# A change to a kernel

A Trainium2 kernel in raw Bass for eight cores. Each change is traced through the code before it is run; then its result is given, and at the end why.

## The inputs

From the reference program:

~~~python
D_MODEL = 1024
BATCH = 8
SEQ = 2048
DEPTH = 1
DEC_BATCH = 128
DEC_SEQ = 8
PAST_LEN = 16384
PAGE_SIZE = 128
D_MIX = D_MODEL
D_REC = D_MIX // 2
D_CONV = D_MIX - D_REC
H_REC = 4
DK = D_REC // H_REC
DV = D_REC // H_REC
CONV_W = 3
D_FF = 4 * D_MODEL
CHUNK = 64
N_MOD = 6
N_IN = 4 * D_REC + 3 * D_CONV
SPLITS = (D_REC, 2 * D_REC, 3 * D_REC, 4 * D_REC,
          4 * D_REC + D_CONV, 4 * D_REC + 2 * D_CONV)
EPS = 1e-6
kernel_name = "hymba_hgrn2_shortconv_adaln_step"
def setup_inputs(seed: int = 0) -> dict:
    key = jax.random.key(seed)
    ks = jax.random.split(key, 16)
    f32 = jnp.float32
    nrm = lambda k, shp, s: jax.random.normal(k, shp, f32) * s
    return {
        "x_prompt": nrm(ks[0], (BATCH, SEQ, D_MODEL), 1.0),
        "x_sample": nrm(ks[1], (DEC_BATCH, DEC_SEQ, D_MODEL), 1.0),
        "state_rec": nrm(ks[2], (DEPTH, DEC_BATCH, H_REC, DK, DV), 1.0),
        "state_conv": nrm(ks[3], (DEPTH, DEC_BATCH, CONV_W - 1, D_CONV), 1.0),
        "c_prompt": nrm(ks[4], (BATCH, D_MODEL), 1.0),
        "c_sample": nrm(ks[5], (DEC_BATCH, D_MODEL), 1.0),
        "lower_bounds": nrm(ks[6], (DEPTH + 1, D_REC), 0.1),
        "w_ada": nrm(ks[7], (DEPTH, D_MODEL, N_MOD * D_MODEL), 0.5 * D_MODEL ** -0.5),
        "b_ada": nrm(ks[8], (DEPTH, N_MOD * D_MODEL), 0.02),
        "w_in": nrm(ks[9], (DEPTH, D_MODEL, N_IN), D_MODEL ** -0.5),
        "w_conv": nrm(ks[10], (DEPTH, CONV_W, D_CONV), CONV_W ** -0.5),
        "g_onorm": 1.0 + nrm(ks[11], (DEPTH, D_REC), 0.02),
        "w_out": nrm(ks[12], (DEPTH, D_MIX, D_MODEL), D_MIX ** -0.5),
        "w_up": nrm(ks[13], (DEPTH, D_MODEL, D_FF), D_MODEL ** -0.5),
        "w_down": nrm(ks[14], (DEPTH, D_FF, D_MODEL), D_FF ** -0.5),
        "g_final": 1.0 + nrm(ks[15], (D_MODEL,), 0.02),
    }
~~~

## The kernel

This version passes the check below. Parts that the changes do not touch are left out, as marked.

~~~python
import heapq
import math
from contextlib import ExitStack
import numpy as np
import concourse.bass as bass
import concourse.mybir as mybir
from concourse.ap import AP
from concourse.bass_utils import run_bass_kernel_spmd
F32 = mybir.dt.float32
BF16 = mybir.dt.bfloat16
ALU = mybir.AluOpType
AF = mybir.ActivationFunctionType
EPS = 1e-6
NCORES = 8
CR8, NCF = 4, 20
# ... lines 16 to 22 stand in the diff
        self.r = []
# ... lines 24 to 29 stand in the diff
class Prog:
    DMA_BW = 330.0
# ... lines 32 to 37 stand in the diff
    BANKS = ["B%d" % i for i in range(8)]
    CAPS = {"G": (2, 4), "M": (1, 2), "N": (0, 1), "U": (2, 3), "O": (1, 2), "D": (0, 1), "P": (0, 2), "X": (0, 8), "Y": (0, 1)}
    FIFO = "PXUN"
    def __init__(self, nc):
        self.nc = nc
        self.ops = []
        self.bufs = {}
# ... lines 45 to 48 left out
        self.vb_of = {}
    def bank(self, cls):
        k = len(self.tenants)
        name = "%s~%d" % (cls, k)
        self.bufs[name] = Buf(name)
        self.tenants.append((cls, name))
        self.vb_of[name] = k
        return k, name
    def buf(self, name, rng=None, group=None):
# ... lines 58 to 60 left out
    def b(self, name):
        x = self.bufs.get(name)
        if x is None:
            x = self.bufs[name] = Buf(name)
        return x
    def overlaps(self, x):
        if x.ov is None:
            x.ov = []
            if x.rng is not None:
                for y in self.bufs.values():
                    if y is not x and y.rng is not None and y.rng[0] < x.rng[1] and x.rng[0] < y.rng[1]:
                        if x.group is None or x.group != y.group:
                            x.ov.append(y)
        return x.ov
    def op(self, eng, fn, r=(), w=(), cost=100.0, dma=None, prio=None):
        o = Op()
        o.eng, o.fn, o.cost, o.dma = eng, fn, cost, dma
# ... lines 78 to 99 stand in the diff
            if len(self.swdge) >= self.SWDGE_DEPTH:
# ... lines 101 to 117 stand in the diff
        ops = self.ops
        succ = [[] for _ in ops]
        for o in ops:
            o.nleft = len(o.preds)
            o.est = 0.0
            for d, raw in o.preds:
                succ[d.idx].append(o)
# ... lines 125 to 129 left out
        ev = []
        left = [0] * len(self.tenants)
        members = [[] for _ in self.tenants]
        for o in ops:
            for v in o.vbs:
# ... lines 135 to 142 left out
        def room(o):
            for v in o.vbs:
                if home[v] is None:
# ... lines 146 to 148 left out
                    spare = len(idle) - sum(max(0, min(lo - count[k], len(turn[k]))) for k, (lo, hi) in self.CAPS.items() if k != c)
# ... lines 150 to 175 left out
        def advance(to):
            while S["tq"] < to - 1e-9:
# ... lines 178 to 185 left out
                for k in r:
                    if queue[k][0][1] <= 1e-6:
                        o, _ = queue[k].pop(0)
# ... lines 189 to 205 left out
        def start(e, now):
# ... lines 207 to 223 left out
            if o is None:
                return
            settle(o)
            order[e].append(o)
            c = o.cost if o.dma is None else {"pool": 600.0, "sp": 400.0, "act": 80.0}[e]
            if e == "pe":
                c = pe_cost(now, c)
            busy[e] = True
            push(now + c, "free", o)
        def finish(o, now):
            for v in o.vbs:
                left[v] -= 1
                if left[v] == 0:
                    push(now + self.LAT[o.eng] + self.PE_SLACK, "bank", v)
            for q in succ[o.idx]:
                if q.dma is not None and q.eng == "pool" and o.dma is None:
                    x = now + self.LAT[o.eng] + self.POOL_SLACK
# ... lines 241 to 247 stand in the diff
                q.nleft -= 1
                if q.nleft == 0:
                    heapq.heappush(late[q.eng], (q.est, q.idx, q))
                    push(max(q.est, now), "ready", q)
        for o in ops:
            if o.nleft == 0:
                heapq.heappush(late[o.eng], (0.0, o.idx, o))
# ... lines 255 to 257 left out
        while True:
            nf = next_fluid()
            if not ev and nf is None:
                break
            if not ev or (nf is not None and nf < ev[0][0]):
                advance(nf + 1e-9)
                continue
            t, _, kind, o = heapq.heappop(ev)
# ... lines 266 to 292 left out
    def emit(self, plan):
# ... lines 294 to 306 left out
        while len(emitted) < total:
            moved = False
            for e in ENGS:
                while ptr[e] < len(order[e]):
# ... lines 311 to 315 left out
                    for d, raw in sorted(o.preds, key=lambda x: -pos[x[0].idx]):
                        if d.chan is not None:
                            key, val = d.chan, d.chn
                        else:
                            if d.eng == e and o.chan is None and e == "pe":
                                continue
                            key, val = d.eng, pos[d.idx] + 1
# ... lines 323 to 348 left out
        with ExitStack() as es:
# ... lines 350 to 360 left out
            def run(e, h):
                for o in order[e]:
                    for key, (val, d) in need_of[o.idx].items():
                        if d.chan is not None:
                            h.wait_ge(csem[key], val * 16)
                        else:
                            h.wait_ge(esem[key], d.cnt)
# ... lines 368 to 376 left out
            def _(t):
                run("pe", t)
            @block.scalar
            def _(t):
                run("act", t)
            @block.vector
            def _(t):
                run("dve", t)
            @block.gpsimd
            def _(t):
                run("pool", t)
            @block.sync
            def _(t):
# ... lines 390 to 397 left out
def assemble(plan):
# ... lines 399 to 414 left out
    P = Prog(nc)
    es = ExitStack()
    es.enter_context(nc.allow_non_contiguous_dma(reason="small one-time strided vector loads / state rows"))
    def mm(specs, r, w, prio=None):
        specs = list(specs)
        def fn(e):
            ins = None
            for (o_, l_, r_, st, sp_) in specs:
                ins = e.matmul(o_, lhsT=l_, rhs=r_, start=st, stop=sp_, skip_group_check=True)
            return ins
        c = sum(max(nfree(s[2]) * 0.4167 + 2.5, 25.0) for s in specs)
        return P.op("pe", fn, r, w, c, prio=prio)
# ... lines 427 to 434 left out
    def act(out, in_, func, r, w, scale=None, bias=None, accum=None, prio=None):
        kw = {}
        c = 70.0 + nfree(in_) * 0.84
        if scale is not None:
            kw["scale"] = scale
            c += 0 if isinstance(scale, float) else 93
        if bias is not None:
            kw["bias"] = bias
            c += 0 if isinstance(bias, float) else 93
        if accum is not None:
            kw["accum_out"] = accum
            c += 93
        return P.op("act", lambda e: e.activation(out=out, in_=in_, func=func, **kw), r, w, c, prio=prio)
# ... lines 448 to 450 left out
    def tt(eng, out, in0, in1, op, r, w, prio=None, mode=1.0):
        return P.op(eng, lambda e: e.tensor_tensor(out=out, in0=in0, in1=in1, op=op), r, w, vec_cost(eng, out, mode), prio=prio)
    def ts(eng, out, in0, s1, s2, op0, op1, r, w, prio=None, mode=2.0):
        if op1 is None:
            f = lambda e: e.tensor_scalar(out=out, in0=in0, scalar1=s1, scalar2=None, op0=op0)
        else:
            f = lambda e: e.tensor_scalar(out=out, in0=in0, scalar1=s1, scalar2=s2, op0=op0, op1=op1)
        return P.op(eng, f, r, w, vec_cost(eng, out, mode), prio=prio)
    def stt(out, in0, scalar, in1, op0, op1, r, w, prio=None):
        return P.op("dve", lambda e: e.scalar_tensor_tensor(out=out, in0=in0, scalar=scalar, in1=in1, op0=op0, op1=op1),
                    r, w, vec_cost("dve", out, 1.0) + 45.0, prio=prio)
# ... lines 462 to 464 left out
    def copy(eng, out, in_, r, w, prio=None):
        if eng == "act":
            return act(out, in_, AF.Copy, r, w, prio=prio)
        return P.op(eng, lambda e: e.tensor_copy(out=out, in_=in_), r, w, vec_cost(eng, out, 1.0), prio=prio)
    def memset(eng, ap, val, w):
        return P.op(eng, lambda e: e.memset(ap, val), [], w, 200.0)
    def dma(eng, out, in_, r, w, nbytes, prio=None, after=()):
# ... lines 472 to 488 left out
    def one(name, shape, dt=F32, offset=None):
        t, rg = place(name, shape, dt, offset)
        P.buf(name, rg)
# ... lines 492 to 494 left out
    class Ring:
        def __init__(self, name, n, shape, dt=F32, offset=None):
            self.t, self.names, self.i = [], [], 0
            for k in range(n):
                t, rg = place("%s%d" % (name, k), shape, dt, offset)
                if offset is not None:
                    offset = rg[1]
                P.buf("%s%d" % (name, k), rg)
                self.t.append(t)
                self.names.append("%s%d" % (name, k))
            self.end = rg[1]
        def take(self):
            k = self.i % len(self.t)
            self.i += 1
            return self.t[k], self.names[k]
    win, win_n = [], []
    for j in range(7):
        t, rg = place("win%d" % j, [128, 8, 512], BF16)
        P.buf("win%d" % j, rg); win.append(t); win_n.append("win%d" % j)
    wout, wout_n = [], []
    for j in range(2):
        t, rg = place("wout%d" % j, [128, 8, 512], BF16)
        P.buf("wout%d" % j, rg); wout.append(t); wout_n.append("wout%d" % j)
    a0 = at["p"]
    hT = [one("hT%d" % i, [128, 8, 256], BF16) for i in range(2)]
    hT.append(one("hT2", [128, 8, 256], BF16, offset=8 * 8192))
# ... lines 521 to 525 left out
    sgR = Ring("sg", 4, [128, 512])
# ... lines 527 to 540 left out
    ucar = one("ucar", [128, 4, 32]); uco = one("uco", [128, 4, 32])
# ... lines 542 to 544 left out
    lbv = one("lbv", [128, 4]); oml = one("oml", [128, 4]); lnoml = one("lnoml", [128, 4])
    vecT = one("vecT", [128, 72]); scT = one("scT", [128, 8, 17], BF16)
    at["p"] = max(at["p"], a0 + 7 * 8192)
    ada0R = Ring("adaf", 4, [128, 8, 512], BF16, offset=k0)
    uT, _ = place("uT", [128, 32, 384], BF16, offset=a0)
# ... lines 550 to 555 left out
    nT = [one("nT%d" % i, [128, 8, 256], BF16, offset=u0 + 4096 * i) for i in range(2)]
# ... lines 557 to 578 left out
    h2T, _ = place("h2T", [128, 8, 384], BF16, offset=w0 + 6 * 2048)
# ... lines 580 to 586 left out
    h2T0, _ = place("h2T0", [128, 3, 8, 128], BF16, offset=xG + 4096)
# ... lines 588 to 598 left out
    gfin_b = one("gfin_b", [128, 1024])
    md0 = at["p"]
    modT = one("modT", [128, 32, 17])
# ... lines 602 to 610 left out
    wcT = vecT[:, 56:68].rearrange("p (j c) -> p j c", c=4); gon = vecT[:, 68:72]
# ... lines 612 to 615 left out
        def take(self):
            k, n = P.bank(self.cls)
            return PSB[plan[0][k] if plan else "B0"], n
    GA, MR, NR, UR, OR, DR, PR, GB, YB = (Banks(c) for c in "GMNUODPXY")
# ... lines 620 to 635 left out
    def load_dn(j, after=()):
# ... lines 637 to 643 left out
    for c0, n in ((CS64, 64), (CS8, 8)):
# ... lines 645 to 658 left out
    def mod_block(bi, first, j0, out_j0):
        if first:
            mod_bank[0] = DR.take()
        bank, bn = mod_bank[0]
        t, n = ada_slot[bi]
        c0 = 0 if first else 68
        for cj in range(4):
            col = c0 + cj * 17
            mm([(bank[:, col:col + 17], t[:, k, cj * 128:(cj + 1) * 128], scT[:, k, :], k == 0, k == 7) for k in range(8)],
               [n, "scT"], [bn])
        if not first:
            tt("dve", modT[:, out_j0:out_j0 + 8, :], bank[:, 0:136].rearrange("p (a b) -> p a b", b=17),
               badaT[:, j0:j0 + 8].unsqueeze(2).to_broadcast([128, 8, 17]), ALU.add, [bn, "vecT"], ["modT%d" % (out_j0 // 8)])
            if out_j0 in (8, 24):
                ts("dve", modT[:, out_j0:out_j0 + 8, :], modT[:, out_j0:out_j0 + 8, :], 1.0, None, ALU.add, None, ["modT%d" % (out_j0 // 8)], ["modT%d" % (out_j0 // 8)])
    def gate_half(bi, g, half, gt, gt_n):
        t, n = ada_slot[bi]
# ... lines 676 to 682 stand in the diff
        dma("sp", gt[0:17, :], src.partition_broadcast(17), [], [gt_n], 17 * 4096, after=after)
        for half in range(2):
            gate_half((4 if g == 0 else 10) + half, g, half, gt, gt_n)
        dma("sp", gate_d[:, g * 1024:(g + 1) * 1024], gt[0:17, :], [gt_n], ["gated%d" % g], 17 * 4096)
    def gates_wide(sample):
        G, gn = (Gs, "Gs") if sample else (Gp, "Gp")
        if sample:
            w_, exn = WF.take()
            ex = w_[:].bitcast(BF16).rearrange("p (k t) -> p k t", k=8)
            for k in range(8):
                copy("pool", ex[:, k, :].rearrange("p (s t) -> p s t", t=8), scT[:, k, 1:17].unsqueeze(2).to_broadcast([128, 16, 8]), ["scT"], [exn])
        for half in range(2):
            t, n = ada_slot[4 + half]
            bank, bn = DR.take()
            specs = []
            for k in range(8):
                lhs = ex[:, k, :] if sample else scT[:, k, 0:1].to_broadcast([128, 128])
# ... lines 700 to 706 stand in the diff
        copy("dve", selb[0:4, :], cF[0:4, 2:4], ["cF"], ["selb"])
        copy("dve", bgr[0:4, :], b_[0:4, :], [bn], ["bgr"])
        tt("dve", c_[0:4, :], b_[0:4, :], bgr[0:4, :], ALU.subtract, [bn, "bgr"], [cn])
        ts("dve", b_[0:4, :], bgr[0:4, :], cF[0:4, 0:1], None, ALU.mult, None, ["bgr", "cF", cn], [bn])
        stt(bgr[0:4, :], c_[0:4, :], cF[0:4, 1:2], b_[0:4, :], ALU.mult, ALU.add, [cn, bn, "cF"], ["bgr"])
    def load_gates(g, sample=True, prompt=True):
        gd = gate_d[:, g * 1024:(g + 1) * 1024]
# ... lines 714 to 717 left out
    def rstd(src, src_n, junk, junk_n):
        s_, sn = stR.take()
        act(junk, src, AF.Square, [src_n], [junk_n, sn], accum=s_[:])
        act(s_[:], s_[:], AF.Ln, [sn], [sn], scale=1.0 / 1024, bias=EPS)
        act(s_[:], s_[:], AF.Exp, [sn], [sn], scale=-0.5)
        return s_, sn
    def fetch(src_d, rdeps, ring=None, eng="act"):
        x, xn = (ring or xnR).take()
        dma(eng, x[:], src_d, rdeps, [xn], 128 * 4096)
        return x, xn
    def normed(src_d, rdeps, buf=None):
        x, xn = buf or fetch(src_d, rdeps)
        nb, nbn = NBR.take()
        nbv = nb[:].bitcast(BF16)
        s_, sn = rstd(x[:], xn, nbv, nbn)
        ts("dve", nbv, x[:], s_[:], None, ALU.mult, None, [xn, sn], [nbn])
        return nbv, nbn
    def sample_mod(nbv, nbn, dst, dst_n, c0, j_sh, j_sc, spare=None):
        M, Mn = NR.take()
# ... lines 737 to 750 stand in the diff
        hcnt[0] += 1
        if kind == "s":
            nbv, nbn = normed(xs_d[:, :], [])
            sample_mod(nbv, nbn, h, hn, 0, 0, 8)
            return h, hn
        nbs = [normed(None, None, fetch(xp_d[(ti * 2 + b) * 128:(ti * 2 + b + 1) * 128, :], [], None, eng)) for b in range(2)]
        for jh in range(2):
            M, Mn = NR.take()
            Mb = M[:, :].bitcast(BF16)
            for b in range(2):
                tr([(Mb[:, j * 256 + b * 128:j * 256 + (b + 1) * 128], nbs[b][0][:, (jh * 4 + j) * 128:(jh * 4 + j + 1) * 128], ident)
                    for j in range(4)], [nbs[b][1], "cB"], [Mn])
# ... lines 763 to 769 stand in the diff
    def norm_first(ti):
        hi = (0, 2, 1)[ti]
        hcnt[0] += 1
        nbs = [normed(None, None, x) for x in xs_first[ti]]
        for jh in range(2):
            M, Mn = NR.take()
            Mb = M[:, :].bitcast(BF16)
# ... lines 777 to 783 stand in the diff
    def mod_first(ti, shift):
        h, hn = hs[ti]
# ... lines 786 to 794 stand in the diff
        tt("dve", shl[:, :, 1:2], v, shl[:, :, 0:1], ALU.subtract, ["modT0", "shl"], ["shl"])
        bank, bn = DR.take()
        for hd in range(4):
            mm([(bank[:, hd * 2:hd * 2 + 2], win[1][:, k, hd * 128:(hd + 1) * 128], shl[:, k, :], k == 0, k == 7) for k in range(8)],
               [win_n[1], "shl"], [bn])
        copy("dve", cfe[:], bank[:, 0:8], [bn], ["cfe"])
        c3 = cfe[:].rearrange("p (h a) -> p h a", a=2)
        tt("dve", c3[:, :, 0:1], c3[:, :, 0:1], c3[:, :, 1:2], ALU.add, ["cfe"], ["cfe"])
        act(ecf[:], c3[:, :, 0:1].rearrange("p h a -> p (h a)"), AF.Exp, ["cfe"], ["ecf"], scale=-1.0)
    state = {"T": None, "dec": None, "uc": None, "mixi": 0}
    def proj(h, hn, blk, heads, TT):
        bank, bn = GA.take()
        for i, hd in enumerate(heads):
            mm([(bank[:, i * TT:(i + 1) * TT], win[blk][:, k, hd * 128:(hd + 1) * 128], h[:, k, 0:TT], k == 0, k == 7) for k in range(8)],
               [win_n[blk], hn], [bn])
        return bank, bn
    def mixer_tile(kind, ti, last, h, hn, xblk, mark=()):
        TT = 256 if kind == "p" else 128
        NB = TT // 128
        C = 64 if kind == "p" else 8
        NCH = TT // C
        NCB = 128 // C
        NH = 512 // TT
# ... lines 818 to 820 left out
        dec, dec_n = (decR if kind == "p" else decS).take()
        qd, nk, Eg = {}, {}, {}
        third = kind == "p" and ti == 2
        first = kind == "p" and ti < 2
        As = []
        for g, heads in enumerate(groups):
            bank, bn = proj(h, hn, 1, heads, TT)
            A_, an = (A2R if third else WF).take()
            act(A_[:], bank[:, :], AF.Exp, [bn], [an], scale=-1.0)
            As.append((A_, an))
            if first:
                continue
            act(A_[:], A_[:], AF.Ln, [an], [an], bias=1.0)
        if first:
            yield "A"
        for g, heads in enumerate(groups):
            A_, an = As[g]
# ... lines 838 to 859 stand in the diff
            bank, bn = GA.take()
            mm([(bank[:, :], h[:, k, b * 128:(b + 1) * 128], win[2][:, k, :], k == 0, k == 7) for k in range(8)], [win_n[2], hn], [bn])
            v_, vn = (vt2R if third else vtR if kind == "p" else vOR).take()
            copy("dve" if first else "act", v_[:], bank[:, :], [bn], [vn])
            vt.append((v_, vn))
        yield "V"
        for g, heads in enumerate(groups):
            bank, bn = proj(h, hn, 0, heads, TT)
            q_, qn = (qd2R if third else qdR).take()
            tt("dve", q_[:], bank[:, :], Eg[g][0][:], ALU.mult, [bn, Eg[g][1]], [qn])
            qd[g] = (q_, qn)
        def hv(d, hd, a, b):
            g, i = hd // NH, hd % NH
            return d[g][0][:, i * TT + a:i * TT + b]
# ... lines 874 to 876 left out
        sg = {}
        for g, heads in enumerate(groups):
            bank, bn = proj(h, hn, 3, heads, TT)
            A_, an = WF.take()
            act(A_[:], bank[:, :], AF.Exp, [bn], [an], scale=-1.0)
            act(A_[:], A_[:], AF.Ln, [an], [an], bias=1.0)
            act(A_[:], A_[:], AF.Exp, [an], [an], scale=-1.0)
# ... lines 884 to 890 stand in the diff
        state["mixi"] += 1
        mx = mix[mi]
        mxn = ["mix%d_%d" % (mi, j) for j in range(8)]
        for b in range(NB):
            t0 = b * 128
            v_, vn = vt[b]
            M, Mn = MR.take()
            Mb = M[:, :].bitcast(BF16)
            tr([(Mb[:, hd * 128:(hd + 1) * 128], hv(nk, hd, t0, t0 + 128), ident) for hd in range(4)], dn(nk) + ["cB"], [Mn])
            k_, kn = (ktR if kind == "p" else kOR).take()
            copy("act", k_[:], Mb[:, 0:512], [Mn], [kn])
            M, Mn = MR.take()
            mm([(M[:, hd * 128:(hd + 1) * 128], hv(nk, hd, t0, t0 + 128), hv(qd, hd, t0, t0 + 128), True, True) for hd in range(4)],
               dn(nk) + dn(qd), [Mn])
            sm, smn = smR.take()
            tt("dve", sm[:].rearrange("p (h t) -> p h t", t=128), M[:, :].rearrange("p (h t) -> p h t", t=128),
               nmask.unsqueeze(1).to_broadcast([128, 4, 128]), ALU.mult, [Mn, "cBm"], [smn])
# ... lines 908 to 916 left out
            if kind == "p":
                for ci in range(NCB):
# ... lines 919 to 925 left out
                    else:
# ... lines 927 to 930 left out
                        copy("act", Sb[:], S_[:], [ssn], [sbn])
                        inter(ci, Sb, sbn)
                        tt("dve", Tn_[:], S_[:], U[:, :], ALU.subtract, [ssn, Un], [tnn])
                    state["T"] = (Tn_, tnn, dec, dec_n, c)
# ... lines 935 to 941 left out
            act(sq[:], O[:, :], AF.Square, [On], [sqn])
            M, Mn = MR.take()
            mm([(M[:, :], onesb, sq[:], True, True)], [sqn, "cB"], [Mn])
            R_, rn = WT.take()
            act(R_[:], M[:, :], AF.Ln, [Mn], [rn], bias=128.0 * EPS)
            act(R_[:], R_[:], AF.Exp, [rn], [rn], scale=-0.5)
            tt("dve", R_[:], O[:, :], R_[:], ALU.mult, [On, rn], [rn])
# ... lines 949 to 955 stand in the diff
        css, ys = [], []
        for g, ccs in enumerate(groups):
            bC, nC = proj(h, hn, 5, ccs, TT)
            cs, csn = ER.take()
            copy("act", cs[:], bC[:, :], [nC], [csn])
            css.append((cs, csn))
        yield "C"
        for g, ccs in enumerate(groups):
            cs, csn = css[g]
            bH, nH = proj(h, hn, 6, ccs, TT)
            ub, ubn = ubR.take()
            y, yn = WF.take()
            ys.append((y, yn))
# ... lines 969 to 985 stand in the diff
                        ub, ubn = ubR.take()
# ... lines 987 to 999 stand in the diff
        for g, ccs in enumerate(groups):
            y, yn = ys[g]
            bB, nB = proj(h, hn, 4, ccs, TT)
            tt("dve", mx[:, 4 + ccs[0]:4 + ccs[0] + NH, 0:TT], bB[:, :].rearrange("p (c t) -> p c t", t=TT),
               y[:].rearrange("p (c t) -> p c t", t=TT), ALU.mult, [nB, yn], [mxn[4 + cc] for cc in ccs])
        yield "B"
        if last or kind == "s":
            if kind == "p":
                dma("sp", convp_d[:, :, :], uc[:, :, :], [ucn], ["convop"], 4096)
            else:
                dma("sp", convs_d[:, :, :], uco[:], ["uco"], ["convos"], 65536)
        if last:
            Tp, tpn, dp, dpn, cp = state["T"]
            y, yn = SbF
            tt("pool", y[:].rearrange("p (h v) -> p h v", v=128), Tp[:].rearrange("p (h v) -> p h v", v=128),
               dp[:, :, cp:cp + 1].to_broadcast([128, 4, 128]), ALU.mult, [tpn, dpn], [yn])
            dma("sp", recp_d[:, :], y[:], [yn], ["recp"], 262144)
        G, gn = (Gp, "Gp") if kind == "p" else (Gs, "Gs")
        for b in range(NB):
            xr, xrn = xrR.take()
            src = xp_d[(ti * 2 + b) * 128:(ti * 2 + b + 1) * 128, :] if kind == "p" else xs_d[:, :]
# ... lines 1021 to 1031 stand in the diff
    def norm2(blocks, h2T, pre, s0=0, got=()):
        for i, blk in enumerate(blocks):
            s = s0 + i
            x = got[i] if i < len(got) else fetch2(blk)
            nbv, nbn = normed(None, None, x)
            dst = h2T0[:, s, :, :] if pre == "h2T0_" else h2T[:, :, s * 128:(s + 1) * 128]
            if blk == SAMPLE:
                sample_mod(nbv, nbn, dst, pre + "%d" % s, 0, 16, 24, x)
                continue
            M, Mn = NR.take()
            Mb = M[:, :].bitcast(BF16)
# ... lines 1043 to 1049 stand in the diff
            bank, bn = GB.take()
            if pre == "h2T0_":
                o3, rhs = bank[:, 0:N].rearrange("p (s t) -> p s t", t=128), lambda k: h2T0[:, :, k, :]
            else:
                o3, rhs = bank[:, 0:N], lambda k: h2T[:, k, 0:N]
            mm([(o3, wup[fc // 4][:, k, (fc % 4) * 128:(fc % 4 + 1) * 128], rhs(k), k == 0, k == 7) for k in range(8)],
               [wup_n[fc // 4]] + [pre + "%d" % s for s in range(len(blocks))], [bn])
            if pre == "h2T0_":
                act(bank[:, 0:N], bank[:, 0:N], AF.Relu, [bn], [bn])
                act(uT[:, fc, 0:N], bank[:, 0:N], AF.Square, [bn], ["uT%d" % fc])
                continue
            W, Wn = WB.take()
            act(W[:, 0:N], bank[:, 0:N], AF.Relu, [bn], [Wn])
            tt("dve", uT[:, fc, 0:N], W[:, 0:N], bank[:, 0:N], ALU.mult, [Wn, bn], ["uT%d" % fc])
            if states and fc % 8 == 4:
                state_step(states.pop(0))
    def state_step(ci):
# ... lines 1067 to 1071 left out
        mm([(U[:, hd * 128:(hd + 1) * 128], kmS[:, hd * 128:(hd + 1) * 128], vS[:, hd * 128:(hd + 1) * 128], True, True)
            for hd in range(4)], ["kmS", "vS"], [Un])
        tt("dve", S[:], S[:], U[:, :], ALU.subtract, [Sn, Un], [Sn])
        tt("pool", v3(S), v3(S), decS.t[0][:, :, ci:ci + 1].to_broadcast([128, 4, 128]), ALU.mult, [Sn, "decs0"], [Sn])
        dma("sp", recs_d[ci], S[:], [Sn], ["recs%d" % ci], 262144)
    def down(blocks, first):
        banks = {}
        xr = {}
        for s, blk in enumerate(blocks):
            xr[s] = xrR.take()
            dma("sp", xr[s][0][:], x1_d[blk], ["x1_%d" % blk], [xr[s][1]], 128 * 4096)
        def part(s, dh, a):
            bank, bn = banks[(s, dh)]
            mm([(bank[:, :], uT[:, a * 8 + k, s * 128:(s + 1) * 128], wdn[dh * 4 + a][:, k, :], a == 0 and k == 0, a == 3 and k == 7)
                for k in range(8)], ["uT%d" % (a * 8 + k) for k in range(8)] + [wdn_n[dh * 4 + a]], [bn])
        def evac(s, dh):
            bank, bn = banks[(s, dh)]
            G, gn = (Gs, "Gs") if blocks[s] == SAMPLE else (Gp, "Gp")
            W, Wn = WB.take()
# ... lines 1091 to 1097 stand in the diff
            s_, sn = rstd(x[:], xn, W[:].bitcast(BF16), Wn)
            stt(x[:], x[:], s_[:], gfin_b[:], ALU.mult, ALU.mult, [xn, sn, "gfin_b"], [xn])
            blk = blocks[s]
            dst = ys_d[:, :] if blk == SAMPLE else yp_d[blk * 128:(blk + 1) * 128, :]
            dma("sp", dst, x[:], [xn], ["y%d" % blk], 128 * 4096)
        def finish(s):
            x, xn = xr[s]
            sums = []
            pieces = [(0, 512, "pool"), (512, 768, "dve"), (768, 1024, "dve")]
            for c0, c1, eng in pieces:
                bank, bn = GB.take()
                dh, h0 = c0 // 512, c0 % 512
                for a in range(4):
                    mm([(bank[:, 0:c1 - c0], uT[:, a * 8 + k, s * 128:(s + 1) * 128], wdn[dh * 4 + a][:, k, h0:h0 + c1 - c0],
                         a == 0 and k == 0, a == 3 and k == 7) for k in range(8)],
# ... lines 1113 to 1124 stand in the diff
            act(s_[:], s_[:], AF.Ln, [sn, an], [sn], scale=1.0 / 1024, bias=a_[:])
            act(s_[:], s_[:], AF.Exp, [sn], [sn], scale=-0.5)
# ... lines 1127 to 1136 stand in the diff
            for dh in range(2):
                for s in range(len(blocks)):
                    banks[(s, dh)] = GB.take()
                for a in range(4):
                    for s in range(len(blocks)):
                        part(s, dh, a)
                for s in range(len(blocks)):
                    evac(s, dh)
            for s in range(len(blocks)):
                final(s)
        else:
            for s in range(len(blocks)):
# ... lines 1149 to 1151 left out
                for dh in range(2):
                    banks[(s, dh)] = GB.take()
# ... lines 1154 to 1161 left out
    SAMPLE = 16
# ... lines 1163 to 1167 left out
    def gen(n_):
        kind, ti = tiles[n_]
# ... lines 1170 to 1200 left out
    steps((0, 1, 2), "G")
    late.append([o for o in P.ops if o.eng == "pe"][-1])
# ... lines 1203 to 1214 left out
        for _ in g_:
# ... lines 1216 to 1247 left out
    WB = WT = View(wall[2:6])
# ... lines 1249 to 1269 left out
def _consts():
    cf = np.zeros((128, NCF), np.float32)
    p = np.arange(128)
    s_, t_ = p[:, None], p[None, :]
# ... lines 1274 to 1285 left out
def kernel(x_prompt, x_sample, state_rec, state_conv, c_prompt, c_sample, lower_bounds, w_ada, b_ada,
# ... lines 1287 to 1302 left out
    for c in range(NCORES):
# ... lines 1304 to 1308 left out
        cc = np.concatenate([c_prompt[c:c + 1], c_sample[16 * c:16 * (c + 1)]], axis=0)
# ... lines 1310 to 1321 left out
~~~

## The check

Each version is built for the chip and then run in the instruction-level simulator with its race detector on. The run must end, and the outputs must be finite and agree with the reference within bounds. A version can fail by a data race, a semaphore race, a deadlock, NaN or inf, wrong values, a read of memory that it has not written, or a refusal by the build. The simulator fills memory that was never written with NaN and refuses most reads of bytes that still belong to an earlier tile. The race detector takes semaphore waits and drains, with what follows from them, as order. Queue order serves between TensorE's matmuls and transposes, except in the row-tile case below; on another engine it does not order a compute instruction's write after an earlier compute instruction's read, whatever the distance. It also counts as data races, when nothing orders them, two engines on one PSUM bank and 32-partition quadrant, reads included; two matmuls from different row tiles of one tiling mode into one bank and quadrant; and two Pool instructions in which different Q7 cores both read or both write the same 16 partitions, the cores being counted from each operand's start partition. A wait on an engine's compute instruction covers its earlier compute instructions. Most reads of SBUF or PSUM bytes last written under another tensor's name are refused, padding included.

## Change 1, to the kernel above

~~~diff
--- before.py
+++ after.py
@@ -16,7 +16,7 @@
 CI, CM64, CM8, NCD, CO, CS64, CS8, NCB_ = 0, 128, 256, 384, 384, 512, 1024, 1536
 ENGS = ["pe", "act", "dve", "pool", "sp"]
 class Buf:
-    __slots__ = ("name", "w", "r", "rng", "group", "ov", "dram")
+    __slots__ = ("name", "w", "r", "rng", "group", "ov", "dram", "sub")
     def __init__(self, name, rng=None, group=None):
         self.name = name
         self.w = None
@@ -24,6 +24,9 @@
         self.rng = rng
         self.group = group
         self.ov = None
+        self.sub = {}
+    def all(self):
+        return [self.w] + self.r + [o for w, r in self.sub.values() for o in [w] + r]
 class Op:
     __slots__ = ("eng", "fn", "chan", "chn", "cost", "dma", "prio", "idx", "preds", "succ", "nleft", "est", "end",
                  "signal", "cnt", "snap", "wn", "vbs", "__dict__")
@@ -32,6 +35,7 @@
     HW_SHARE = 0.15
     SWDGE_DEPTH = 6
     LAT = {"pe": 200.0, "act": 180.0, "dve": 180.0, "pool": 200.0, "sp": 60.0}
+    OWN = 190.0
     PE_SLACK = 300.0
     DMA_SLACK = 4000.0
     POOL_SLACK = 3000.0
@@ -78,22 +82,33 @@
         o.idx = len(self.ops)
         o.prio = self.base + o.idx if prio is None else prio
         o.signal = False
-        reads = [self.b(x) for x in r]
-        writes = [self.b(x) for x in w]
+        reads = [(self.b(x.split("#")[0]), x.partition("#")[2]) for x in r]
+        writes = [(self.b(x.split("#")[0]), x.partition("#")[2]) for x in w]
         preds = {}
         def add(d, raw):
             if d is None or d is o:
                 return
             preds[d.idx] = preds.get(d.idx, False) or raw
-        for x in reads:
-            add(x.w, True)
-        for x in writes:
-            for y in [x] + self.overlaps(x):
-                add(y.w, False)
-                for q in y.r:
-                    add(q, False)
+        for x, s in reads:
+            if s:
+                add(x.sub[s][0] if s in x.sub and x.sub[s][0] is not None else x.w, True)
+            else:
+                add(x.w, True)
+                for p, _ in x.sub.values():
+                    add(p, True)
+        for x, s in writes:
+            if s:
+                p, q = x.sub.get(s, (None, []))
+                for d in [x.w, p] + x.r + q:
+                    add(d, False)
+            else:
+                for d in x.all():
+                    add(d, False)
+            for y in self.overlaps(x):
+                for d in y.all():
+                    add(d, False)
         o.preds = [(self.ops[i], raw) for i, raw in preds.items()]
-        o.vbs = sorted({self.vb_of[x.name] for x in reads + writes if x.name in self.vb_of})
+        o.vbs = sorted({self.vb_of[x.name] for x, _ in reads + writes if x.name in self.vb_of})
         o.wn = w[0] if w else "-"
         o.chan = None
         if dma is not None and eng == "pool":
@@ -101,17 +116,22 @@
                 o.preds.append((self.swdge[-self.SWDGE_DEPTH], True))
             self.swdge.append(o)
         if dma is not None:
-            key = eng + ((":in:" + writes[0].name) if (writes and (writes[0].rng is not None or not reads)) else (":out:" + reads[0].name))
+            key = eng + ((":in:" + writes[0][0].name) if (writes and (writes[0][0].rng is not None or not reads)) else (":out:" + reads[0][0].name))
             o.chan = key
             self.chans.setdefault(key, 0)
             self.chans[key] += 1
             o.chn = self.chans[key]
-        for x in writes:
-            x.w = o
-            x.r = []
-        for x in reads:
-            if x not in writes:
-                x.r.append(o)
+        for x, s in writes:
+            if s:
+                x.sub[s] = (o, [])
+            else:
+                x.w, x.r, x.sub = o, [], {}
+        for x, s in reads:
+            if (x, s) not in writes and (x, "") not in writes:
+                if s:
+                    x.sub.setdefault(s, (None, []))[1].append(o)
+                else:
+                    x.r.append(o)
         self.ops.append(o)
         return o
     def schedule(self):
@@ -241,7 +261,7 @@
                 elif o.dma is not None:
                     x = now + (0.0 if q.eng == "sp" else self.DMA_SLACK)
                 elif q.eng == o.eng:
-                    x = now + (60.0 if q.eng != "pe" else 0.0)
+                    x = now + (self.OWN if q.eng != "pe" else 0.0)
                 else:
                     x = now + self.LAT[o.eng] + (self.PE_SLACK if q.eng == "pe" else 0.0)
                 q.est = max(q.est, x)
@@ -676,7 +696,7 @@
         bank, bn = DR.take()
         mm([(bank[0:17, :], scT[:, k, :], t[:, k, :], k == 0, k == 7) for k in range(8)], [n, "scT"], [bn])
         c0 = half * 512
-        tt("dve", gt[0:17, c0:c0 + 512], bank[0:17, :], gt[0:17, c0:c0 + 512], ALU.add, [bn, gt_n], [gt_n])
+        tt("dve", gt[0:17, c0:c0 + 512], bank[0:17, :], gt[0:17, c0:c0 + 512], ALU.add, [bn, "%s#%d" % (gt_n, half)], ["%s#%d" % (gt_n, half)])
     def gates(g, after=()):
         gt, gt_n = xrR.take()
         src = bg_d[g * 1024:(g + 1) * 1024]
@@ -700,7 +720,7 @@
                 specs.append((bank[:, :], lhs, t[:, k, :], k == 0, False))
             specs.append((bank[:, :], selb[0:4, half:half + 1].to_broadcast([4, 128]), bgr[0:4, :], False, True))
             mm(specs, [n, "scT", "selb", "bgr"] + ([exn] if sample else []), [bn])
-            copy("act", G[:, half * 512:(half + 1) * 512], bank[:, :], [bn], [gn])
+            copy("act", G[:, half * 512:(half + 1) * 512], bank[:, :], [bn], ["%s#%d" % (gn, half)])
     def bias_rows():
         (b_, bn), (c_, cn) = WT.take(), WT.take()
         dma("sp", b_[0:4, :], bg4_d[:, :], [], [bn], 4 * 2048)
@@ -737,14 +757,14 @@
         Mb = M[:, :].bitcast(BF16)
         tr([(Mb[:, j * 128:(j + 1) * 128], nbv[:, j * 128:(j + 1) * 128], ident) for j in range(8)], [nbn, "cB"], [Mn])
         for jh in range(2):
-            W, Wn = (spare[0][:, jh * 512:(jh + 1) * 512], spare[1]) if spare else WT.take()
+            W, Wn = (spare[0][:, jh * 512:(jh + 1) * 512], "%s#%d" % (spare[1], jh)) if spare else WT.take()
             trv = Mb[:, jh * 512:(jh + 1) * 512].rearrange("p (j s t) -> p j s t", s=16, t=8)
             tmv = W[:].rearrange("p (j s t) -> p j s t", s=16, t=8)
             hv = dst[:, jh * 4:(jh + 1) * 4, c0:c0 + 128].rearrange("p j (s t) -> p j s t", t=8)
             scb = AP(modT, (j_sc + 4 * jh) * 17 + 1, [[544, 128], [17, 4], [1, 16], [0, 8]])
             shb = AP(modT, (j_sh + 4 * jh) * 17 + 1, [[544, 128], [17, 4], [1, 16], [0, 8]])
             tt("dve", tmv, trv, scb, ALU.mult, [Mn, "modT%d" % (j_sc // 8)], [Wn])
-            tt("dve", hv, tmv, shb, ALU.add, [Wn, "modT%d" % (j_sh // 8)], [dst_n])
+            tt("dve", hv, tmv, shb, ALU.add, [Wn, "modT%d" % (j_sh // 8)], ["%s#%d" % (dst_n, jh)])
     def norm1(kind, ti, eng="act"):
         hi = (0, 2, 1)[hcnt[0]] if hcnt[0] < 3 else (hcnt[0] + 1) % 2
         h, hn = hT[hi], "hT%d" % hi
@@ -763,7 +783,7 @@
             for j in range(4):
                 jj = jh * 4 + j
                 ts("dve", h[:, jj, :], Mb[:, j * 256:(j + 1) * 256], modT[:, 8 + jj, 0:1], modT[:, jj, 0:1], ALU.mult, ALU.add,
-                   [Mn, "modT0", "modT1"], [hn], mode=1.0)
+                   [Mn, "modT0", "modT1"], ["%s#%d" % (hn, jj)], mode=1.0)
         return h, hn
     hcnt = [0]
     xs_first = {}
@@ -777,7 +797,7 @@
             for b in range(2):
                 tr([(Mb[:, j * 256 + b * 128:j * 256 + (b + 1) * 128], nbs[b][0][:, (jh * 4 + j) * 128:(jh * 4 + j + 1) * 128], ident)
                     for j in range(4)], [nbs[b][1], "cB"], [Mn])
-            copy("act" if jh else "dve", nT[ti][:, jh * 4:(jh + 1) * 4, :], Mb[:, :].rearrange("p (j t) -> p j t", t=256), [Mn], ["nT%d" % ti])
+            copy("act" if jh else "dve", nT[ti][:, jh * 4:(jh + 1) * 4, :], Mb[:, :].rearrange("p (j t) -> p j t", t=256), [Mn], ["nT%d#%d" % (ti, jh)])
         return hT[hi], "hT%d" % hi
     def load_first(ti):
         xs_first[ti] = [fetch(xp_d[(ti * 2 + b) * 128:(ti * 2 + b + 1) * 128, :], [], xeR if ti == 1 else None, "pool") for b in range(2)]
@@ -786,9 +806,9 @@
         for jj in range(8):
             if shift:
                 ts("dve", h[:, jj, :], nT[ti][:, jj, :], modT[:, 8 + jj, 0:1], modT[:, jj, 0:1], ALU.mult, ALU.add,
-                   ["nT%d" % ti, "modT0", "modT1"], [hn], mode=4.0)
+                   ["nT%d#%d" % (ti, jj // 4), "modT0", "modT1"], ["%s#%d" % (hn, jj)])
             else:
-                ts("dve", h[:, jj, :], nT[ti][:, jj, :], modT[:, 8 + jj, 0:1], None, ALU.mult, None, ["nT%d" % ti, "modT1"], [hn], mode=4.0)
+                ts("dve", h[:, jj, :], nT[ti][:, jj, :], modT[:, 8 + jj, 0:1], None, ALU.mult, None, ["nT%d#%d" % (ti, jj // 4), "modT1"], ["%s#%d" % (hn, jj)])
     def shift_first():
         v = modT[:, 0:8, 0:1]
         copy("dve", shl[:, :, 0:1], v, ["modT0"], ["shl"])
@@ -838,22 +858,22 @@
             L_, ln_ = (E2R if third else ER).take(); C_, cn = (WT if first or third else WF).take()
             if first:
                 for i, hd in enumerate(heads):
-                    ts("dve", A_[:, i * TT:(i + 1) * TT], A_[:, i * TT:(i + 1) * TT], ecf[:, hd:hd + 1], None, ALU.mult, None, [an, "ecf"], [an])
+                    ts("dve", A_[:, i * TT:(i + 1) * TT], A_[:, i * TT:(i + 1) * TT], ecf[:, hd:hd + 1], None, ALU.mult, None, ["%s#%d" % (an, i), "ecf"], ["%s#%d" % (an, i)])
                 act(A_[:], A_[:], AF.Ln, [an], [an], bias=1.0)
             act(A_[:], A_[:], AF.Exp, [an], [an], scale=-1.0)
             for i, hd in enumerate(heads):
-                act(L_[:, i * TT:(i + 1) * TT], A_[:, i * TT:(i + 1) * TT], AF.Ln, [an, "oml", "lbv"], [ln_],
+                act(L_[:, i * TT:(i + 1) * TT], A_[:, i * TT:(i + 1) * TT], AF.Ln, [an, "oml", "lbv"], ["%s#%d" % (ln_, i)],
                     scale=oml[:, hd:hd + 1], bias=lbv[:, hd:hd + 1])
             scan(C_[:], smask, L_[:], ["cBm", ln_], [cn])
             act(L_[:], C_[:], AF.Exp, [cn], [ln_])
             for i, hd in enumerate(heads):
-                act(C_[:, i * TT:(i + 1) * TT], C_[:, i * TT:(i + 1) * TT], AF.Exp, [cn, "lnoml"], [cn], scale=-1.0, bias=lnoml[:, hd:hd + 1])
+                act(C_[:, i * TT:(i + 1) * TT], C_[:, i * TT:(i + 1) * TT], AF.Exp, ["%s#%d" % (cn, i), "lnoml"], ["%s#%d" % (cn, i)], scale=-1.0, bias=lnoml[:, hd:hd + 1])
             k_, kn = (nk2R if third else nkR).take()
             stt(k_[:], A_[:], 1.0, C_[:], ALU.subtract, ALU.mult, [an, cn], [kn])
             nk[g] = (k_, kn)
             Eg[g] = (L_, ln_)
             ev = L_[:].rearrange("p (h c t) -> p h c t", h=NH, t=C)
-            copy("pool", dec[:, heads[0]:heads[0] + NH, 0:NCH], ev[:, :, :, C - 1], [ln_], [dec_n])
+            copy("pool", dec[:, heads[0]:heads[0] + NH, 0:NCH], ev[:, :, :, C - 1], [ln_], ["%s#%d" % (dec_n, g)])
         yield "F"
         vt = []
         for b in range(NB):
@@ -884,7 +904,7 @@
             s_, sn = (sg2R if third else sgR).take()
             for i, hd in enumerate(heads):
                 stt(s_[:, i * TT:(i + 1) * TT], bank[:, i * TT:(i + 1) * TT], gon[:, hd:hd + 1], A_[:, i * TT:(i + 1) * TT], ALU.mult, ALU.mult,
-                    [bn, "vecT", an], [sn])
+                    [bn, "vecT", an], ["%s#%d" % (sn, i)])
             sg[g] = (s_, sn)
         yield "G"
         mi = (0, 1, 2, 0, 1, 0, 2, 1, 0)[state["mixi"]]
@@ -949,7 +969,7 @@
             for g, heads in enumerate(groups):
                 h0 = heads[0]
                 tt("dve" if last else "pool", mx[:, h0:h0 + NH, t0:t0 + 128], R_[:, h0 * 128:(h0 + NH) * 128].rearrange("p (h t) -> p h t", t=128),
-                   sg[g][0][:].rearrange("p (h t) -> p h t", t=TT)[:, :, t0:t0 + 128], ALU.mult, [rn, sg[g][1]], [mxn[hd] for hd in heads])
+                   sg[g][0][:].rearrange("p (h t) -> p h t", t=TT)[:, :, t0:t0 + 128], ALU.mult, [rn, sg[g][1]], ["%s#%d" % (mxn[hd], b) for hd in heads])
         yield "R"
         if kind == "p":
             uc, ucn = ucR.take()
@@ -969,17 +989,17 @@
             if kind == "p":
                 uv = ub[:, :, 0:258]
                 if state["uc"] is None:
-                    memset("pool", uv[:, :, 0:2], 0.0, [ubn])
+                    memset("pool", uv[:, :, 0:2], 0.0, [ubn + "#c"])
                 else:
-                    copy("pool", uv[:, :, 0:2], state["uc"][0][:, ccs[0]:ccs[0] + 2, :], [state["uc"][1]], [ubn])
+                    copy("pool", uv[:, :, 0:2], state["uc"][0][:, ccs[0]:ccs[0] + 2, :], [state["uc"][1] + "#%d" % g], [ubn + "#c"])
                 tt("dve", uv[:, :, 2:258], cs[:].rearrange("p (c t) -> p c t", t=256), bH[:, :].rearrange("p (c t) -> p c t", t=256), ALU.mult,
-                   [csn, nH], [ubn])
-                copy("pool", uc[:, ccs[0]:ccs[0] + 2, :], uv[:, :, 256:258], [ubn], [ucn])
+                   [csn, nH], [ubn + "#u"])
+                copy("pool", uc[:, ccs[0]:ccs[0] + 2, :], uv[:, :, 256:258], [ubn + "#u"], [ucn + "#%d" % g])
                 for i, cc in enumerate(ccs):
                     yi = y[:, i * 256:(i + 1) * 256]
-                    act(yi, uv[:, i, 0:256], AF.Copy, [ubn, "vecT"], [yn], scale=wcT[:, 0, cc:cc + 1])
+                    act(yi, uv[:, i, 0:256], AF.Copy, [ubn, "vecT"], ["%s#%d" % (yn, i)], scale=wcT[:, 0, cc:cc + 1])
                     for j in (1, 2):
-                        stt(yi, uv[:, i, j:j + 256], wcT[:, j, cc:cc + 1], yi, ALU.mult, ALU.add, [ubn, "vecT", yn], [yn])
+                        stt(yi, uv[:, i, j:j + 256], wcT[:, j, cc:cc + 1], yi, ALU.mult, ALU.add, [ubn, "vecT", "%s#%d" % (yn, i)], ["%s#%d" % (yn, i)])
             else:
                 for i, cc in enumerate(ccs):
                     if i > 0 and i % 2 == 0:
@@ -987,13 +1007,14 @@
                     uf = ub[:].rearrange("p a b -> p (a b)")
                     uv = uf[:, (i % 2) * 160:(i % 2) * 160 + 160].rearrange("p (s t) -> p s t", t=10)
                     w8 = lambda t: t.rearrange("p (s t) -> p s t", t=8)
-                    copy("pool", uv[:, :, 0:2], ucar[:, cc, :].rearrange("p (s j) -> p s j", j=2), ["ucar"], [ubn])
-                    tt("dve", uv[:, :, 2:10], w8(cs[:, i * 128:(i + 1) * 128]), w8(bH[:, i * 128:(i + 1) * 128]), ALU.mult, [csn, nH], [ubn])
-                    copy("pool", uco[:, cc, :].rearrange("p (s j) -> p s j", j=2), uv[:, :, 8:10], [ubn], ["uco"])
+                    copy("pool", uv[:, :, 0:2], ucar[:, cc, :].rearrange("p (s j) -> p s j", j=2), ["ucar"], ["%s#c%d" % (ubn, i % 2)])
+                    tt("dve", uv[:, :, 2:10], w8(cs[:, i * 128:(i + 1) * 128]), w8(bH[:, i * 128:(i + 1) * 128]), ALU.mult, [csn, nH], ["%s#u%d" % (ubn, i % 2)])
+                    copy("pool", uco[:, cc, :].rearrange("p (s j) -> p s j", j=2), uv[:, :, 8:10], ["%s#u%d" % (ubn, i % 2)], ["uco#%d" % cc])
                     yv = w8(y[:, i * 128:(i + 1) * 128])
-                    act(yv, uv[:, :, 0:8], AF.Copy, [ubn, "vecT"], [yn], scale=wcT[:, 0, cc:cc + 1])
+                    act(yv, uv[:, :, 0:8], AF.Copy, ["%s#c%d" % (ubn, i % 2), "%s#u%d" % (ubn, i % 2), "vecT"], ["%s#%d" % (yn, i)], scale=wcT[:, 0, cc:cc + 1])
                     for j in (1, 2):
-                        stt(yv, uv[:, :, j:j + 8], wcT[:, j, cc:cc + 1], yv, ALU.mult, ALU.add, [ubn, "vecT", yn], [yn])
+                        stt(yv, uv[:, :, j:j + 8], wcT[:, j, cc:cc + 1], yv, ALU.mult, ALU.add,
+                            ["%s#c%d" % (ubn, i % 2), "%s#u%d" % (ubn, i % 2), "vecT", "%s#%d" % (yn, i)], ["%s#%d" % (yn, i)])
         if kind == "p":
             state["uc"] = (uc, ucn)
         yield "H"
@@ -1021,11 +1042,11 @@
             dma("sp", xr[:], src, [], [xrn], 128 * 4096, after=mark)
             for dh in range(2):
                 bank, bn = PR.take()
-                mm([(bank[:, :], mx[:, j, b * 128:(b + 1) * 128], wout[dh][:, j, :], j == 0, j == 7) for j in range(8)], mxn + [wout_n[dh], gn], [bn])
+                mm([(bank[:, :], mx[:, j, b * 128:(b + 1) * 128], wout[dh][:, j, :], j == 0, j == 7) for j in range(8)], mxn + [wout_n[dh], "%s#%d" % (gn, dh)], [bn])
                 W, Wn = WT.take()
                 sl = slice(dh * 512, (dh + 1) * 512)
-                tt("dve", W[:], bank[:, :], G[:, sl], ALU.mult, [bn, gn], [Wn])
-                tt("dve" if last else "pool", xr[:, sl], xr[:, sl], W[:], ALU.add, [xrn, Wn], [xrn])
+                tt("dve", W[:], bank[:, :], G[:, sl], ALU.mult, [bn, "%s#%d" % (gn, dh)], [Wn])
+                tt("dve" if last else "pool", xr[:, sl], xr[:, sl], W[:], ALU.add, ["%s#%d" % (xrn, dh), Wn], ["%s#%d" % (xrn, dh)])
             dma("sp", x1_d[xblk + b], xr[:], [xrn], ["x1_%d" % (xblk + b)], 128 * 4096)
     def fetch2(blk):
         return fetch(x1_d[blk], ["x1_%d" % blk], None, "sp")
@@ -1043,7 +1064,7 @@
             tr([(Mb[:, j * 128:(j + 1) * 128], nbv[:, j * 128:(j + 1) * 128], ident) for j in range(8)], [nbn, "cB"], [Mn, pre + "%d" % s])
             for j in range(8):
                 ts("dve", dst[:, j, :], Mb[:, j * 128:(j + 1) * 128], modT[:, 24 + j, 0:1], modT[:, 16 + j, 0:1],
-                   ALU.mult, ALU.add, [Mn, "modT2", "modT3"], [pre + "%d" % s], mode=1.0)
+                   ALU.mult, ALU.add, [Mn, "modT2", "modT3"], [pre + "%d#%d" % (s, j)], mode=1.0)
     def up(blocks, h2T, pre, f0=0, f1=32):
         N = 128 * len(blocks)
         for fc in range(f0, f1):
@@ -1091,7 +1112,7 @@
             sl = slice(dh * 512, (dh + 1) * 512)
             x, xn = xr[s]
             tt("dve", W[:], bank[:, :], G[:, sl], ALU.mult, [bn, gn], [Wn])
-            tt("pool", x[:, sl], x[:, sl], W[:], ALU.add, [xn, Wn], [xn])
+            tt("pool", x[:, sl], x[:, sl], W[:], ALU.add, ["%s#%d" % (xn, dh), Wn], ["%s#%d" % (xn, dh)])
         def final(s):
             x, xn = xr[s]
             W, Wn = WB.take()
@@ -1113,12 +1134,12 @@
                        ["uT%d" % (a * 8 + k) for k in range(8)] + [wdn_n[dh * 4 + a]], [bn])
                 W, Wn = WB.take()
                 tt("dve", W[:, 0:c1 - c0], bank[:, 0:c1 - c0], Gp[:, c0:c1], ALU.mult, [bn, "Gp"], [Wn])
-                tt(eng, x[:, c0:c1], x[:, c0:c1], W[:, 0:c1 - c0], ALU.add, [xn, Wn], [xn])
+                tt(eng, x[:, c0:c1], x[:, c0:c1], W[:, 0:c1 - c0], ALU.add, [xn + "#%d" % c0, Wn], [xn + "#%d" % c0])
                 s_, sn = stR.take()
-                act(W[:].bitcast(BF16)[:, 0:c1 - c0], x[:, c0:c1], AF.Square, [xn], [Wn, sn], accum=s_[:])
+                act(W[:].bitcast(BF16)[:, 0:c1 - c0], x[:, c0:c1], AF.Square, [xn + "#%d" % c0], [Wn, sn], accum=s_[:])
                 sums.append((s_, sn))
                 if c1 < 1024:
-                    tt("pool", x[:, c0:c1], x[:, c0:c1], gfin_b[:, c0:c1], ALU.mult, [xn, "gfin_b"], [xn])
+                    tt("pool", x[:, c0:c1], x[:, c0:c1], gfin_b[:, c0:c1], ALU.mult, [xn + "#%d" % c0, "gfin_b"], [xn + "#%d" % c0])
             (a_, an), (b_, bn), (s_, sn) = sums
             tt("dve", a_[:], a_[:], b_[:], ALU.add, [an, bn], [an])
             ts("dve", a_[:], a_[:], 1.0 / 1024, EPS, ALU.mult, ALU.add, [an], [an])
@@ -1127,10 +1148,10 @@
             blk = blocks[s]
             rows = yp_d[blk * 128:(blk + 1) * 128, :]
             y, yn = xnR.take()
-            stt(y[:, 768:1024], x[:, 768:1024], s_[:], gfin_b[:, 768:1024], ALU.mult, ALU.mult, [xn, sn, "gfin_b"], [yn])
-            ts("dve", y[:, 512:768], x[:, 512:768], s_[:], None, ALU.mult, None, [xn, sn], [yn])
+            stt(y[:, 768:1024], x[:, 768:1024], s_[:], gfin_b[:, 768:1024], ALU.mult, ALU.mult, [xn + "#768", sn, "gfin_b"], [yn + "#1"])
+            ts("dve", y[:, 512:768], x[:, 512:768], s_[:], None, ALU.mult, None, [xn + "#512", sn], [yn + "#0"])
             z, zn = xnR.take()
-            act(z[:, 0:512], x[:, 0:512], AF.Copy, [xn, sn], [zn], scale=s_[:])
+            act(z[:, 0:512], x[:, 0:512], AF.Copy, [xn + "#0", sn], [zn], scale=s_[:])
             dma("act", rows[:, 0:512], z[:, 0:512], [zn], ["y%da" % blk], 128 * 2048)
             dma("sp", rows[:, 512:1024], y[:, 512:1024], [yn], ["y%db" % blk], 128 * 2048)
         if first:
~~~

### Trace

Step 1. The hunks, in order.
- Buf gains `sub` and `all()`. `OWN = 190.0` replaces the 60 ns own-engine estimate, which only shapes the schedule.
- `op` splits names at `#`. It tracks a writer and a reader list per piece. Channel keys use `writes[0][0].name`.
- gate_half: `gt_n#half`. gates_wide: `gn#half`.
- sample_mod: spare `#jh`, dst `#jh`. norm1: `hn#jj`. norm_first: `nT#jh`. mod_first: reads `nT#(jj//4)`, writes `hn#jj`.
- mixer: `an#i`, `ln_#i`, `cn#i`, `dec_n#g`, `sn#i`, `mxn#b`.
- conv: `ubn#c`, `ubn#u`, `ucn#g`, `yn#i` for prompt; `ubn#c0/#u0/#c1/#u1`, `uco#cc`, `yn#i` for sample.
- output: `gn#dh`, `xrn#dh`. norm2: `pre s#j`. down: `xn#dh`, and in finish `xn#0/#512/#768`, `yn#0/#1`.
No shape, address, PSUM bank or operand changes. Only the order edges change.

Step 2. The tracker's rules. A piece read takes that piece's writer, else `x.w`. A whole read takes `x.w` and every piece writer. A whole write takes `x.all()` and resets `sub = {}`. A piece write takes `for d in [x.w, p] + x.r + q`: the last whole writer, whole readers, and the same key's writer and readers. Overlapping buffers contribute `y.all()`. Two different keys therefore get no edge. This is sound if different keys of one buffer are byte-disjoint, or if a whole write stands between them; a whole read orders the piece writers before it, not the piece readers.

Step 3. Does a piece read after a whole write find its writer? `an#i` in the first branch: the whole Exp left `x.w` and an empty `sub`, so the ts takes `x.w`. The following whole Ln takes both piece writers. `cn#i`: scan is `x.w`, and the Exp into L_ is in `x.r`, so the in-place ACT write has both edges. Same-engine edges are dropped only under `e == "pe"` in the printed emit lines. Closed.

Step 4. hT: prompt tiles use keys 0..7, one 256-column row each, while the sample tile uses keys 0 and 1, four rows each. The keys mean different bytes. Is there a whole access between? `proj` reads `hn` whole on PE, taking all piece writers, and lands in `x.r`, which no piece write clears. A later `hn#0` takes those readers, so old `#2` and `#3` writers are ordered through PE. Closed. For h2T, the `up` matmuls read `pre + "%d" % s` whole, and for prompt blocks the transpose also claims the whole name.

Step 5. `ln_#i`, `sn#i`, `yn#i`: widths are 256 for prompt, 128 for sample. ln_ has the scan's whole read and a whole Exp write. sg is read whole in the mx multiply. y is read whole as `[nB, yn]` in the B stage. Each mix of keys is separated by a whole access.

Step 6. mix: key b covers columns b*128 onward. The out-projection reads `mxn` whole, and sample has b = 0 on the same columns. nT: `jj//4` matches the copy's `jh*4:(jh+1)*4`. uc: key g is chunks 2g and 2g+1 in every prompt tile, and its piece readers are kept under the same key. G, xr: key dh is 512 columns on both sides. In finish, 0/512/768 match the pieces, and the whole DMA load precedes them. dec: key g for prompt, and sample has one group. No gap here.

Step 7. ub. Prompt and sample both call `ubR.take()`. Prompt views `ub[:, :, 0:258]`: `#c` is columns 0:2 of both rows, `#u` columns 2:258. Sample views the same buffer flat: `#c0/#u0` in elements 0..159, `#c1/#u1` in 160..319. So `#c` and `#u` overlap all four sample keys. With 258-wide rows (the shape is left out), element 258 is row 1 column 0 for prompt. It is also 160 + 9*10 + 8, inside sample `#u1`.

Step 8. Is there a whole access between them? Prompt to sample: ACT and stt read `ubn` whole, so they are in `x.r`. The Pool copy `uv[:, :, 256:258]` reads only `ubn + "#u"`, and sample `#u1` covers flat 256 and 257 without an edge to it. A later DVE wait on Pool might cover that one by chance.

Step 9. Sample to prompt. In the sample branch no operation names `ubn` whole: the ACT copy and both stt read `#c0/#u0` or `#c1/#u1`, and the uco copy reads `#u0`/`#u1`. These land only in `sub["c0"]` and the like. The next prompt use of the slot runs `copy("pool", uv[:, :, 0:2], ..., [ubn + "#c"])`. Its edges are `x.w`, `sub["c"]`, `x.r` (earlier prompt readers), and the reader of `ucn#g`, whose source was written in an earlier prompt tile. None belongs to the sample tile. The old code had the sample stt readers in `x.r` of `ubn`, which ordered this.

Step 10. Could another edge close it? The Pool copy needs nothing from the sample tile, and the scheduler starts any ready operation on an idle Pool. It may be placed before or during the sample conv. It then writes flat 0, 1, 258 and 259 while DVE writes 258/259 through `#u1`, and ACT and DVE read 0 and 1. The prompt DVE `#u` write also lacks edges to sample ACT and Pool readers. It does wait for its own PE bank and ACT copy `csn`, which may order it behind the sample's ACT. The Pool `#c` write has no such cover.

Step 11. Does a prompt tile follow the sample on the same slot? The tile list and ring length of ubR are left out. Each tile takes two slots. The separate `last` flag, tied to prompt state, and nine tiles with sample not among the first three, fit a sample tile in the middle with prompt tiles after it.

Step 12. Weighing. Most pieces are disjoint or fenced by a whole access. The ub buffer alone uses two partitions of the same bytes with piece-only readers in the sample branch. The forecast is an unordered Pool write against sample DVE/ACT accesses, reported by the race detector before any output comparison. The remaining doubt is the unseen tile order and ring length.

Verdict before the run: it fails with a data race (chance of passing: 17 in 100).

### Result

The version failed with a data race.

~~~text
RaceCondition: Single-core race (core 0)
WRITE(ub0_84) without proper synchronization with prior op WRITE(ub0_84) which is Pool instruction #94, but this WRITE is only synchronized with Pool instructions through #89.
Prior Instruction I-10094 :  PL TensorCopy out=[dt.float32@ub0_84_set:[[520, 128], [10, 16], [1, 2]]] in=[dt.float32@ucar_87_set:[[128, 128], [1, 32]]] 
Current Instruction I-10097 :  PL TensorCopy out=[dt.float32@ub0_84_set:[[520, 128], [260, 2], [1, 2]]] in=[dt.float32@uc1_90_set:[[8, 128], [1, 4]]] 
~~~

## Why change 1 failed

Another version passed the same check. Against the failing version:

~~~diff
--- before.py
+++ after.py
@@ -16,7 +16,7 @@
 CI, CM64, CM8, NCD, CO, CS64, CS8, NCB_ = 0, 128, 256, 384, 384, 512, 1024, 1536
 ENGS = ["pe", "act", "dve", "pool", "sp"]
 class Buf:
-    __slots__ = ("name", "w", "r", "rng", "group", "ov", "dram", "sub")
+    __slots__ = ("name", "w", "r", "rng", "group", "ov", "dram", "sub", "old")
     def __init__(self, name, rng=None, group=None):
         self.name = name
         self.w = None
@@ -25,8 +25,11 @@
         self.group = group
         self.ov = None
         self.sub = {}
+        self.old = []
+    def renew(self):
+        self.r, self.sub, self.old = [], {}, [o for o in self.all() if o is not None]
     def all(self):
-        return [self.w] + self.r + [o for w, r in self.sub.values() for o in [w] + r]
+        return self.old + [self.w] + self.r + [o for w, r in self.sub.values() for o in [w] + r]
 class Op:
     __slots__ = ("eng", "fn", "chan", "chn", "cost", "dma", "prio", "idx", "preds", "succ", "nleft", "est", "end",
                  "signal", "cnt", "snap", "wn", "vbs", "__dict__")
@@ -99,7 +102,7 @@
         for x, s in writes:
             if s:
                 p, q = x.sub.get(s, (None, []))
-                for d in [x.w, p] + x.r + q:
+                for d in x.old + [x.w, p] + x.r + q:
                     add(d, False)
             else:
                 for d in x.all():
@@ -125,7 +128,7 @@
             if s:
                 x.sub[s] = (o, [])
             else:
-                x.w, x.r, x.sub = o, [], {}
+                x.w, x.r, x.sub, x.old = o, [], {}, []
         for x, s in reads:
             if (x, s) not in writes and (x, "") not in writes:
                 if s:
@@ -526,6 +529,7 @@
         def take(self):
             k = self.i % len(self.t)
             self.i += 1
+            P.bufs[self.names[k]].renew()
             return self.t[k], self.names[k]
     win, win_n = [], []
     for j in range(7):
~~~

The message names two Pool copies into `ub0_84`. The earlier, I-10094, reads `ucar` and is the sample branch's copy under `"%s#c%d" % (ubn, i % 2)`. The later, I-10097, reads `uc1` and is a prompt tile's copy under `ubn + "#c"`. Its pattern `[[260, 2], [1, 2]]` writes flat elements 0, 1, 260 and 261. Sample `#c0` covers 0 and 1; sample `#c1` covers 260 and 261 (160 + 10*10).

A piece write takes only `[x.w, p] + x.r + q`, with `p` and `q` looked up under its own key. `sub["c0"]` and `sub["c1"]` are therefore not consulted, and no sample operation names `ubn` whole. The later copy gets no edge to #94 and is synchronized only through #89. The deciding rules are the check's, that queue order on Pool does not order the two writes, and the code's, that different keys get no edge. Before the change both copies wrote plain `ubn`, so the chain of `x.w` edges ordered them; the printed same-engine skip holds only for `e == "pe"`.

The repair calls `renew()` in `take()`, moving every earlier access of the slot into `old`, and piece writes add `x.old`. This supplies the missing edge and so cures the ordering, for the DVE and ACT accesses of the slot as well.

On a chip. This kernel was not run on a chip.

The trace in hindsight. The forecast was right. Steps 7 and 9 decided it: two key sets over the same bytes, with no whole access in the sample branch. Step 7's "258-wide rows", given as an assumption, is false: the row step is 260, so row 1 column 0 is element 260, inside `#c1`. Step 10's "0, 1, 258 and 259" is false: 0, 1, 260 and 261. Step 9's "the reader of `ucn#g`" is false: the edge goes to its writer. Step 12's "sample DVE/ACT accesses" misses the reported pair, both Pool writes. Its "ub buffer alone" holds only for pieces that are not fenced: on `xnR`, `spare` `#1` covers 512:1024 while `y` `#0` covers 512:768, but `fetch2`'s DMA writes the whole name between them. Step 1's "Only the order edges change" is false as well: `mod_first` drops `mode=4.0` from its two `ts` calls, which changes their cost estimates, and the banks come from the plan that the scheduler makes. Neither is the fault. Step 11 guessed at left-out tile order and ring length; the message settles that a prompt copy follows a sample copy on `ub0`. The repair also orders the DVE/ACT pairs.

To carry over, for the check. When dependency tracking is split into keyed pieces of a reused ring slot, check that every tenant's keys mean the same bytes, or that a write of the whole buffer or a hand-over at `take()` stands between tenants.
